# A change to a kernel

A Trainium2 kernel in raw Bass. Each change is traced through the code before it is run; then its result is given, and at the end why.

## The inputs

From the reference program:

~~~python
D_MODEL = 1024
BATCH = 1
SEQ = 256
DEPTH = 2
N_GMLP_GROUPS = 8
GMLP_GROUP_DIM = 64
GMLP_WIDTH = N_GMLP_GROUPS * GMLP_GROUP_DIM
CHUNK = 128
N_SB_HEADS = 8
SB_HEAD_DIM = 64
SB_WIDTH = N_SB_HEADS * SB_HEAD_DIM
SB_BLOCK = 128
EVEN_IN_WIDTH = 2 * GMLP_WIDTH + 3 * SB_WIDTH
EVEN_MIX_WIDTH = GMLP_WIDTH + SB_WIDTH
CONV_WIDTH = D_MODEL
CONV_K = 3
N_GROUPS = 4
EXPERTS_PER_GROUP = 8
N_EXPERTS = N_GROUPS * EXPERTS_PER_GROUP
EXPERT_TOP_K = 2
EXPERT_FF = 512
EPS = 1e-6
N_EVEN = (DEPTH + 1) // 2
N_ODD = DEPTH // 2
kernel_name = "hybrid_gmlp_stickbreak_shortconv_hmoe"
_drawn_inputs = setup_inputs
def setup_inputs(seed: int = 0) -> dict:
    key = jax.random.key(seed)
    ks = jax.random.split(key, 18)
    f32 = jnp.float32
    nrm = lambda k, shape, scale: jax.random.normal(k, shape, f32) * scale
    return {
        "x": jax.random.normal(ks[0], (BATCH, SEQ, D_MODEL), f32),
        "even_w_in": nrm(ks[1], (N_EVEN, D_MODEL, EVEN_IN_WIDTH), D_MODEL ** -0.5),
        "even_w_out": nrm(ks[2], (N_EVEN, EVEN_MIX_WIDTH, D_MODEL), EVEN_MIX_WIDTH ** -0.5),
        "gmlp_w_s": nrm(ks[3], (N_EVEN, N_GMLP_GROUPS, CHUNK, CHUNK), CHUNK ** -0.5),
        "gmlp_b_s": 1.0 + nrm(ks[4], (N_EVEN, N_GMLP_GROUPS, CHUNK), 0.1),
        "gmlp_v_gain": 1.0 + nrm(ks[5], (N_EVEN, N_GMLP_GROUPS, GMLP_GROUP_DIM), 0.05),
        "odd_w_in": nrm(ks[6], (N_ODD, D_MODEL, 3 * CONV_WIDTH), D_MODEL ** -0.5),
        "odd_conv_w": nrm(ks[7], (N_ODD, CONV_K, CONV_WIDTH), CONV_K ** -0.5),
        "odd_w_out": nrm(ks[8], (N_ODD, CONV_WIDTH, D_MODEL), CONV_WIDTH ** -0.5),
        "norm_mix": 1.0 + nrm(ks[9], (DEPTH, D_MODEL), 0.05),
        "norm_ffn": 1.0 + nrm(ks[10], (DEPTH, D_MODEL), 0.05),
        "router_group": nrm(ks[11], (DEPTH, D_MODEL, N_GROUPS), D_MODEL ** -0.5),
        "router_expert": nrm(ks[12], (DEPTH, N_GROUPS, D_MODEL, EXPERTS_PER_GROUP), D_MODEL ** -0.5),
        "w_gate": nrm(ks[13], (DEPTH, N_EXPERTS, D_MODEL, EXPERT_FF), D_MODEL ** -0.5),
        "w_up": nrm(ks[14], (DEPTH, N_EXPERTS, D_MODEL, EXPERT_FF), D_MODEL ** -0.5),
        "w_down": nrm(ks[15], (DEPTH, N_EXPERTS, EXPERT_FF, D_MODEL), EXPERT_FF ** -0.5),
        "norm_final": 1.0 + nrm(ks[16], (D_MODEL,), 0.05),
    }
def setup_inputs(seed=0):
    import zlib
    import numpy as np
    out = dict(_drawn_inputs(seed))
    spreads = {}
    factors = {}
    for name, (base, spread) in spreads.items():
        noise = np.random.default_rng([zlib.crc32(name.encode()), seed]).standard_normal(out[name].shape)
        drawn = base * np.exp(spread * noise) if base else spread * noise
        out[name] = __import__('jax').numpy.asarray(drawn.astype(out[name].dtype))
    for name, factor in factors.items():
        out[name] = (out[name] * factor).astype(out[name].dtype)
    return out
~~~

## The kernel

This version passes the check below. Parts that the changes do not touch are left out, as marked.

~~~python
from contextlib import ExitStack, contextmanager
import concourse.bass as bass
from concourse import mybir
F32 = mybir.dt.float32
F32R = mybir.dt.float32r
I32 = mybir.dt.int32
ALU = mybir.AluOpType
ACT = mybir.ActivationFunctionType
AX_X = mybir.AxisListType.X
P = 128
D = 1024
S = 256
TT = S // P
K = D // P
HK = K // 2
HD = 64
NH = 8
W1 = NH * HD
G = 4
EG = 8
NE = G * EG
FF = 512
CAP = 32
NP = P // CAP
FP = FF // NP
DP = D // NP
CONV = 3
EPS = 1e-6
BIG = 1e30
LINEAR = 40.0
RING = 9
LAG = 2
SLOT = 4096
TRI = 3
TURNS = (NE - 1) // TRI
REST = NE - TURNS * TRI
TRIS = TURNS + 1
CHUNKS = 2
KC = K // CHUNKS
MAX_MORE = (S - 1) // CAP
MAX_TOTAL = 2 * S // CAP
L_EVEN = 0
EARLY = TURNS * TRI
PER_MOE = 3 * NE - 2
L_MOE = [7, 7 + PER_MOE + 8]
L_ODD = 7 + PER_MOE
L_GAIN = L_MOE[1] + PER_MOE
def trunk(nc, x_in, even_w_in, even_w_out, gmlp_w_s, gmlp_b_s, gmlp_v_gain, odd_w_in, odd_conv_w,
          odd_w_out, norm_mix, norm_ffn, router_group, router_expert, w_gate, w_up, w_down,
          norm_final, out):
    with ExitStack() as ctx:
        def sb(name, cols, dt=F32, rows=P):
            return ctx.enter_context(nc.sbuf_tensor(name, [rows, cols], dt))
        def sem(name):
            return ctx.enter_context(nc.semaphore(name))
# ... lines 56 to 61 left out
        x_flat = sb("x", TT * D)
        x = x_flat[:, :].rearrange("p (t d) -> p t d", t=TT)
        hn_flat, hn_halves = sb_halves("hn", TT * D)
        hn = hn_flat[:, :].rearrange("p (t k q) -> p t k q", t=TT, k=K)
        fin = hn_flat[:, :].rearrange("p (t d) -> p t d", t=TT)
# ... lines 67 to 87 left out
        ybuf = m[:, 1024:1024 + 4 * (S + PAD)].rearrange("p (j t) -> p j t", j=4)
        cv = m[:, 2056:3080].rearrange("p (j t) -> p j t", j=4)
        used_m = [0]
        def temp(cols):
            at = used_m[0]
            used_m[0] += cols
            assert used_m[0] <= 3080
            return m[:, at:at + cols]
        xg = temp(K * TRI * CAP).rearrange("p (k c) -> p k c", k=K)
        sel = temp(TT * TRI * CAP).rearrange("p (t c) -> p t c", t=TT)
        wsel = temp(TT * P).rearrange("p (t c) -> p t c", t=TT)
        cmb = temp(TT * P)
        sg = temp(FP)
        hh = temp(FP)
        hhT = temp(P)
        yy = temp(DP)
        lg = temp(TT * (G + NE)).rearrange("p (t e) -> p t e", t=TT)
        TAIL = 6
        ml = temp(TT * (NE + TAIL)).rearrange("p (t e) -> p t e", t=TT)
        mr = temp(TT * (NE + TAIL)).rearrange("p (t e) -> p t e", t=TT)
        top8 = temp(TT * 8).rearrange("p (t e) -> p t e", t=TT)
        pair8 = temp(TT * 8).rearrange("p (t e) -> p t e", t=TT)
        chosen = temp(TT * NE).rearrange("p (t e) -> p t e", t=TT)
        ex = temp(TT * NE).rearrange("p (t e) -> p t e", t=TT)
        rk = temp(TT * NE).rearrange("p (t e) -> p t e", t=TT)
        gs = temp(TT * G).rearrange("p (t g) -> p t g", t=TT)
        pen = temp(TT * G).rearrange("p (t g) -> p t g", t=TT)
        (gmax, gneg, gidx, eneg, gsum, den) = (temp(TT) for _ in range(6))
        over = temp(NE * MAX_MORE).rearrange("p (e r) -> p e r", e=NE)
        more = temp(NE)
        HALO = NE // 2
        sums = [temp(HALO + NE) for _ in range(2)]
        ident, below, upto, nlin, ones, nones, diag = (sb(n, P) for n in (
            "ident", "below", "upto", "nlin", "ones", "nones", "diag"))
        count = sb("count", S)
        rank32 = sb("rank32", NE)
        eps = sb("eps", 1)
        gains = sb("gains", 4 * K)[:, :].rearrange("p (n k) -> p n k", n=4)
        rows = sb("rows", P, rows=28)
        colsT = sb("colsT", 28)
        rgraw = sb("rgraw", 2 * K * G)[:, :].rearrange("p (l k g) -> p l k g", l=2, k=K)
        reraw_flat = sb("reraw", 2 * K * NE)
        reraw = reraw_flat[:, :].rearrange("p (l g k e) -> p l g k e", l=2, g=G, k=K)
        att_out = reraw_flat[:, :].rearrange("p (j t) -> p j t", j=2)
        rw = sb("rw", 2 * K * (G + NE))[:, :].rearrange("p (l k e) -> p l k e", l=2, k=K)
        junk = sb("junk", 16)
        ssq = sb("ssq", TT)
        rstd = sb("rstd", TT)
        ssv = sb("ssv", TT * NH)
        rsv = sb("rsv", TT * NH)
        pos = sb("pos", TT * (NE + 1))
        cw = sb("cw", TT * (NE + 1))
        extra = sb("extra", 2 * NE + 1, I32)
        psum = ctx.enter_context(nc.psum_tensor("psum", [P, 8, 512], F32))
        bank = [psum[:, i, :] for i in range(8)]
        GU, YB, BA, BB = bank[4], bank[5], bank[6], bank[7]
        landed = [sem(f"landed{i}") for i in range(RING)]
        gate_used, out_half = sem("gate_used"), sem("out_half")
# ... lines 146 to 156 left out
        std_ready, rstd_ready = sem("std_ready"), sem("rstd_ready")
# ... lines 158 to 174 left out
        o_ready = sem("o_ready")
# ... lines 176 to 181 left out
        wsel_ready, cmb_turned, cmb_ready = sem("wsel_ready"), sem("cmb_turned"), sem("cmb_ready")
        gu_ready, silu_ready, h_ready = sem("gu_ready"), sem("silu_ready"), sem("h_ready")
        h_turned, hhT_ready, y_ready, yy_ready = sem("h_turned"), sem("hhT_ready"), sem("y_ready"), sem("yy_ready")
        xs = [{n: sem(f"x{n}{l}") for n in (
            "landed", "gate", "sel", "gathered", "xg", "gu", "silu", "h", "turned", "evac", "y", "yy", "done")}
            for l in range(2)]
        block = ctx.enter_context(nc.Block())
        def slot(n):
            return ring[:, (n % RING) * SLOT:(n % RING + 1) * SLOT]
        def wide(n):
            return slot(n).rearrange("p (k f) -> p k f", k=K)
        def tall(n):
            return slot(n).rearrange("p (j d) -> p j d", j=4)
# ... lines 195 to 198 left out
        def used_up(n):
            for l in range(2):
                if L_MOE[l] <= n < L_MOE[l] + PER_MOE:
                    n -= L_MOE[l]
                    if n >= 3 * EARLY:
                        n += 2
                    e, mat = divmod(n, 3)
                    return (gate_used, gu_ready, y_ready)[mat], after(l, e)
            if n < L_MOE[0]:
# ... lines 208 to 214 stand in the diff
            return n - L_EVEN if n < L_MOE[0] else L_MOE[0] - L_EVEN + n - L_ODD
        def wait_landed(eng, n, turns=0):
            eng.wait_ge(landed[n % RING], (turns + (n // RING + (n % RING > 0))) * 16)
        @contextmanager
        def further(eng):
            total = eng.value_load(extra[0:1, 2 * NE:2 * NE + 1], min_val=0, max_val=MAX_TOTAL)
            @contextmanager
            def each():
                with eng.Fori(0, NE) as e:
                    blocks = eng.value_load(extra[0:1, bass.ds(e, 1)], min_val=0, max_val=MAX_MORE)
# ... lines 225 to 233 left out
        def after(l, e):
            return e + (NE * l + 1)
        def rest_entry(l, e):
            return L_MOE[l] + 3 * e - 2
        def after_z(l, e):
            return e + ((NE + 1) * l + 2)
# ... lines 240 to 242 left out
        def _(sp):
            def load(n, src, dst):
                sp.dma_start(dst, src).then_inc(landed[n % RING], 16)
            def fill(n, src, dst):
# ... lines 247 to 249 left out
                if former >= 0:
                    sp.wait_ge(*used_up(former))
# ... lines 252 to 256 left out
            def load_early(l, i):
                w = (w_gate, w_up)[i][l, EARLY].rearrange("(p k) f -> p k f", k=K)
                for half in range(2):
                    sp.dma_start(early[i][half].rearrange("p (k f) -> p k f", k=HK),
                                 w[:, HK * half:HK * (half + 1), :]).then_inc(early_landed[i], 16)
            def expert(l, b, i):
                e = b * TRI + i
                for mat, (w, used) in enumerate(((w_gate, gate_used), (w_up, gu_ready), (w_down, y_ready))):
                    n = L_MOE[l] + 3 * i + mat
                    src = w[l, e].rearrange("(j p) d -> p j d", p=P) if mat == 2 else \
                        w[l, e].rearrange("(p k) f -> p k f", k=K)
                    dst = tall(n) if mat == 2 else wide(n)
                    if isinstance(b, int):
                        if (l, i, mat) == (0, TRI - 1, 1):
                            sp.wait_ge(even_lo, 6)
                            load_early(l, 0)
                        fill(n, src, dst)
                    else:
                        sp.wait_ge(used, after(l, e - TRI) if mat == 0 else after(l, e - TRI))
                        load(n, src, dst)
            def experts(l):
# ... lines 278 to 284 stand in the diff
                with sp.Fori(1, TURNS) as b:
                    for i in range(TRI):
                        expert(l, b, i)
                for e in range(EARLY, NE):
# ... lines 289 to 293 left out
                X = xs[l]
                sp.wait_ge(extra_ready, l + 1)
                with further(sp) as each:
                    with each() as (e, r, n):
                        for mat, w in enumerate((w_gate, w_up, w_down)):
                            sp.wait_ge(X[("done", "gate", "gu")[mat]], n)
                            if mat < 2:
                                src = w[l, e].rearrange("(p k) f -> p k f", k=K)
                                dst = xb.rearrange("p (k f) -> p k f", k=K)
                            else:
                                src = w[l, e].rearrange("(j p) d -> p j d", p=P)
                                dst = xb.rearrange("p (j d) -> p j d", j=4)
                            sp.dma_start(dst, src).then_inc(X["landed"], 16)
            def small_loads():
                sp.dma_start(rows[0:24, :], odd_conv_w[0].rearrange("c (j p) -> (c j) p", p=P)).then_inc(smalls_loaded[2], 16)
                sp.dma_start(rows[24:28, :], gmlp_v_gain[0].rearrange("(j a) d -> j (a d)", a=2)).then_inc(smalls_loaded[3], 16)
                for l in range(2):
                    sp.dma_start(rgraw[:, l], router_group[l].rearrange("(p k) g -> p k g", k=K)).then_inc(smalls_loaded[5], 16)
                    sp.dma_start(reraw[:, l], router_expert[l].rearrange("g (p k) e -> p g k e", k=K)).then_inc(smalls_loaded[6], 16)
            for t in range(TT):
                sp.dma_start(x[:, t, :], x_in[0, t * P:(t + 1) * P, :]).then_inc(x_loaded[t], 16)
            sp.dma_start(gains[:, 0:4:2, :], norm_mix.rearrange("n (p k) -> p n k", k=K)).then_inc(smalls_loaded[0], 16)
            sp.dma_start(gains[:, 1:4:2, :], norm_ffn.rearrange("n (p k) -> p n k", k=K)).then_inc(smalls_loaded[1], 16)
            for n, c in enumerate((2, 3, 4, 1, 0)):
                if n == 0:
                    for half in range(2):
                        ks = slice(HK * half, HK * (half + 1))
                        sp.dma_start(wide(L_EVEN)[:, ks, :], cols(even_w_in[0], c)[:, ks, :]).then_inc(first_landed[half], 16)
# ... lines 322 to 333 left out
            for t in range(TT):
                sp.wait_ge(final_ready, t + 1)
                sp.dma_start(out[0, t * P:(t + 1) * P, :], fin[:, t, :]).then_inc(out_stored, 16)
            sp.wait_ge(out_stored, 16 * TT)
        @block.gpsimd
        def _(pool):
            steps = [0]
            def link(ins):
                steps[0] += 1
                ins.then_inc(pool_step, 1)
                pool.wait_ge(pool_step, steps[0])
# ... lines 345 to 374 left out
        def _(act):
            steps = [0]
            def link(ins):
                steps[0] += 1
                ins.then_inc(act_step, 1)
                act.wait_ge(act_step, steps[0])
# ... lines 381 to 385 left out
            def weight_hi(n, half):
# ... lines 387 to 393 left out
                act.activation(hi_slot(n)[:, c], slot(n)[:, c], ACT.Copy).then_inc(w_hi, 1)
            def roots(n):
                preload(ACT.Sqrt)
                for t in range(TT):
# ... lines 398 to 402 left out
                    act.activation(ssq[:, t:t + 1], ssq[:, t:t + 1], ACT.Sqrt, bias=eps[:, 0:1],
                                   scale=1.0 / D).then_inc(std_ready, 1)
            def norm(n):
# ... lines 406 to 411 left out
                act.activation(hn[:, 1, HK:].rearrange("p k q -> p q k"),
                               x[:, 1, :].rearrange("p (q k) -> p q k", k=K)[:, :, HK:],
                               ACT.Copy, scale=rstd[:, 1:2]).then_inc(hn_act, 1)
# ... lines 415 to 418 left out
                if n % 2 == 0:
                    for j in range(4):
                        act.wait_ge(turned, 4 * n + j + 1)
                        for kk in range(2):
                            k = 2 * j + kk
                            last = act.activation(hT_hi[:, k, :], bank[4 + j][:, kk * S:(kk + 1) * S], ACT.Copy,
                                                  scale=gains[:, n, k:k + 1])
# ... lines 426 to 429 left out
                for j in (1, 3):
                    act.wait_ge(turned, 4 * n + j + 1)
                    for kk in range(2):
                        k = 2 * j + kk
                        last = act.activation(hT[:, k, :], bank[4 + j][:, kk * S:(kk + 1) * S], ACT.Copy,
                                              scale=gains[:, n, k:k + 1])
                    last.then_inc(hT_act, 1)
                preload(ACT.Exp)
            def even():
# ... lines 439 to 443 left out
                for j in range(2):
                    act.wait_ge(q_ready, j + 1)
                    act.activation(qT[:, 2 * j:2 * j + 2, :], bank[j][:, :].rearrange("p (j t) -> p j t", j=2),
                                   ACT.Copy, scale=HD ** -0.5).then_inc(q_taken, 1)
                hi(2)
                hi(3)
                def logs(h0):
                    for h in range(h0, h0 + 4):
                        act.wait_ge(clip_ready, h + 1)
                        ins = act.activation(att[h % 4], att[h % 4], ACT.Exp)
# ... lines 454 to 456 left out
                    for h in range(h0, h0 + 4):
                        act.activation(att[h % 4], att[h % 4], ACT.Ln, bias=1.0).then_inc(ln_ready, 1)
# ... lines 459 to 472 left out
                act.activation(ssv[:, :], ssv[:, :], ACT.Sqrt, bias=eps[:, 0:1], scale=1.0 / HD).then_inc(stdv_ready, 1)
                act.wait_ge(z_ready, NH)
                act.dma_start(ws, gmlp_w_s[0].rearrange("g t s -> t g s")).then_inc(ws_loaded, 16)
                for a in range(2):
                    src = gmlp_b_s[0].rearrange("(j a) t -> a j t", a=2)[a]
                    act.dma_start(bs[64 * a:64 * a + 64], src.partition_broadcast(HD)).then_inc(bs_loaded, 16)
# ... lines 479 to 484 left out
                for j in range(4):
                    act.wait_ge(gate_made, j + 1)
                    act.activation(mix_hi[0][:, j, :], uT[:, j, :], ACT.Copy).then_inc(even_hi, 1)
                act.wait_ge(av_taken, 1)
                act.activation(mix_hi[0][:, 4:6, :], att_out, ACT.Copy).then_inc(even_hi, 1)
                act.wait_ge(av_ready, 2)
                act.activation(mix_hi[0][:, 6:8, :], bank[4][:, :].rearrange("p (j t) -> p j t", j=2),
                               ACT.Copy).then_inc(even_hi, 1)
                hi(6)
            def odd():
# ... lines 495 to 498 left out
                def c_copy(s):
                    if s:
                        act.wait_ge(y_made, 2)
                    for j in range(2):
                        act.wait_ge(pc_ready, 2 * s + j + 1)
                        act.activation(cbuf[:, 2 * j:2 * j + 2, :], bank[j][:, :].rearrange("p (j t) -> p j t", j=2),
                                       ACT.Copy).then_inc(pc_taken, 1)
                def mixer_hi(s):
                    for j in range(2):
                        act.wait_ge(mix_made, 2 * s + j + 1)
                        act.activation(mix_hi[1][:, 4 * s + 2 * j:4 * s + 2 * j + 2, :], cv[:, 2 * j:2 * j + 2, :],
                                       ACT.Copy).then_inc(mix_hi_made, 1)
# ... lines 511 to 513 left out
                hi(3)
                mixer_hi(0)
                hi(4)
                c_copy(1)
                hi(5)
                hi(6)
                mixer_hi(1)
                hi(7)
            def expert(l, e):
                act.wait_ge(gu_ready, after(l, e))
                act.activation(sg, GU[:, 0:FP], ACT.Silu).then_inc(silu_ready, 1)
                act.wait_ge(cmb_turned, after(l, e))
                act.activation(cmb, BB[:, 0:S], ACT.Copy).then_inc(cmb_ready, 1)
                act.wait_ge(h_turned, after(l, e))
                act.activation(hhT, BA[:, 0:P], ACT.Copy).then_inc(hhT_ready, 1)
                act.wait_ge(y_ready, after(l, e))
                act.activation(yy, YB[:, 0:DP], ACT.Copy).then_inc(yy_ready, 1)
            def moe(l):
                act.wait_ge(tops_ready, l + 1)
                for t in range(TT):
                    act.activation(gs[:, t, :], lg[:, t, 0:G], ACT.Exp, bias=gneg[:, t:t + 1], accum_out=gsum[:, t:t + 1])
                    last = act.activation(ex[:, t, :], ml[:, t, 0:NE], ACT.Exp, bias=eneg[:, t:t + 1])
                last.then_inc(exps_ready, 1)
                preload(ACT.Silu)
                with act.Fori(0, TURNS) as b:
                    for i in range(TRI):
                        expert(l, b * TRI + i)
                for i in range(REST):
                    expert(l, TURNS * TRI + i)
                X = xs[l]
                act.wait_ge(extra_ready, l + 1)
                with further(act) as each:
                    with each() as (e, r, n):
                        act.wait_ge(X["gu"], n)
                        act.activation(sg, GU[:, 0:FP], ACT.Silu).then_inc(X["silu"], 1)
                        act.wait_ge(X["turned"], n)
                        act.activation(cmb, BB[:, 0:S], ACT.Copy)
                        act.activation(hhT, BA[:, 0:P], ACT.Copy).then_inc(X["evac"], 1)
                        act.wait_ge(X["y"], n)
                        act.activation(yy, YB[:, 0:DP], ACT.Copy).then_inc(X["yy"], 1)
                    act.wait_ge(X["done"], each.total + 1)
                    preload(ACT.Sqrt)
            norm(0)
            even()
            norm(1)
            moe(0)
            norm(2)
            odd()
# ... lines 562 to 573 stand in the diff
            def link(ins):
                steps[0] += 1
# ... lines 576 to 584 stand in the diff
                    dve.tensor_copy(xt, src).then_inc(x_ready, 1)
            def weight_lo(n, half):
                c = slice(SLOT // 2 * half, SLOT // 2 * (half + 1))
                dve.wait_ge(w_hi, 2 * split_number(n) + half + 1)
                dve.tensor_tensor(lo_slot(n)[:, c], slot(n)[:, c], hi_slot(n)[:, c].bitcast(F32),
                                  ALU.subtract).then_inc(w_lo, 1)
            def norm(n):
# ... lines 592 to 598 stand in the diff
                    dve.wait_ge(std_ready, TT * n + t + 1)
                    dve.reciprocal(rstd[:, t:t + 1], ssq[:, t:t + 1]).then_inc(rstd_ready, 1)
                    dve.wait_ge(rstd_ready, TT * n + t + 1)
                    ks = slice(0, K) if t == 0 else slice(0, HK)
# ... lines 603 to 612 stand in the diff
                        dve.wait_ge(hi_made, 2 * n + j + 1)
                        for kk in range(2):
                            k = 2 * j + kk
                            last = dve.scalar_tensor_tensor(out=hT_lo[n // 2][:, k, :], in0=bank[4 + j][:, kk * S:(kk + 1) * S],
                                                            scalar=gains[:, n, k:k + 1], in1=hT_hi[:, k, :].bitcast(F32),
                                                            op0=ALU.mult, op1=ALU.subtract)
                        last.then_inc(lo_made, 1)
                    weight_lo(L_EVEN if n == 0 else L_ODD, 1)
                    return
                for j in (0, 2):
                    dve.wait_ge(turned, 4 * n + j + 1)
                    dve.tensor_tensor(hT[:, 2 * j:2 * j + 2, :], bank[4 + j][:, :].rearrange("p (k t) -> p k t", k=2),
                                      gains[:, n, 2 * j:2 * j + 2].unsqueeze(2).to_broadcast([P, 2, S]),
                                      ALU.mult).then_inc(hT_dve, 1)
            def even():
                L = L_EVEN
                def lo(i):
                    for half in range(2):
                        weight_lo(L + i, half)
# ... lines 632 to 664 left out
                for t in range(TT):
                    dve.wait_ge(v_gelu, t + 1)
                    link(dve.tensor_tensor(vsq, v[:, t, :], v[:, t, :], ALU.mult))
                    ins = dve.tensor_reduce(ssv[:, NH * t:NH * (t + 1)], vsq.rearrange("p (g c) -> p g c", g=NH),
                                            AX_X, ALU.add)
                    ins.then_inc(ssv_ready, 1) if t == TT - 1 else link(ins)
# ... lines 671 to 714 left out
            def odd():
# ... lines 716 to 725 left out
                def conv(s):
# ... lines 727 to 729 left out
                    for tap in range(CONV):
                        for j in range(4):
                            w = colsT[:, tap * K + 4 * s + j:tap * K + 4 * s + j + 1]
                            src = ybuf[:, j, tap:tap + S]
                            if tap == 0:
                                ins = dve.tensor_scalar(cv[:, j, :], src, w, None, ALU.mult)
                            else:
                                ins = dve.scalar_tensor_tensor(out=cv[:, j, :], in0=src, scalar=w, in1=cv[:, j, :],
# ... lines 738 to 767 left out
            def fillers():
                for lt in (ml[:, :, NE:], pair8[:, :, 2:]):
                    ins = dve.memset(lt, -4 * BIG)
                link(ins)
            def route(l):
# ... lines 773 to 775 left out
                for t in range(TT):
                    ins = dve.scalar_tensor_tensor(out=gs[:, t, :], in0=lg[:, t, 0:G], scalar=gmax[:, t:t + 1],
# ... lines 778 to 780 left out
                for t in range(TT):
                    ins = dve.tensor_scalar(pen[:, t, :], rank32[:, 0:G], gidx[:, t:t + 1], -BIG,
                                            ALU.not_equal, ALU.mult)
                link(ins)
                for t in range(TT):
                    ins = dve.tensor_tensor(ml[:, t, 0:NE].rearrange("p (g e) -> p g e", g=G),
# ... lines 787 to 789 left out
                for t in range(TT):
                    ins = dve.max(top8[:, t, :], ml[:, t, :])
                link(ins)
                link(dve.tensor_copy(pair8[:, :, 0:2], top8[:, :, 0:2]))
                for t in range(TT):
                    ins = dve.match_replace(mr[:, t, :], pair8[:, t, :], ml[:, t, :], -8 * BIG)
# ... lines 796 to 813 left out
            def more_blocks(l):
# ... lines 815 to 823 left out
                while step < NE:
                    src, dst = sums[n % 2], sums[(n + 1) % 2]
# ... lines 826 to 841 left out
            def weigh(l, e):
# ... lines 843 to 847 left out
                last.then_inc(wsel_ready, 1)
# ... lines 849 to 856 left out
            def expert(l, T, i, last_turn=False, last=False):
                e = T * TRI + i
                if i == 0 and not last_turn:
                    select(l, T + 1)
                dve.wait_ge(gu_ready, after(l, e))
                dve.wait_ge(silu_ready, after(l, e))
                dve.tensor_tensor(hh, GU[:, FP:2 * FP], sg, ALU.mult).then_inc(h_ready, 1)
                if i == TRI - 1:
                    gather(l, T + 1)
                if not last:
                    dve.wait_ge(cmb_turned, after(l, e))
                    weigh(l, e + 1)
            def moe(l):
                dve.memset(cmb, 0.0).then_inc(cmb_ready, 1)
                dve.memset(yy, 0.0).then_inc(yy_ready, 1)
# ... lines 872 to 874 left out
                expert_weights(l)
                weigh(l, 0)
                gather(l, 0)
                more_blocks(l)
                with dve.Fori(0, TURNS) as b:
                    for i in range(TRI):
                        expert(l, b, i)
                for i in range(REST):
                    expert(l, TURNS, i, last_turn=True, last=i == REST - 1)
                X = xs[l]
                with further(dve) as each:
                    with each() as (e, r, n):
                        dve.wait_ge(X["done"], n)
                        for t in range(TT):
                            c = at(e, t)
                            ranks = count[:, bass.ds((r + 1) * CAP, CAP)]
                            dve.tensor_scalar(sel[:, t, 0:CAP], ranks, pos[:, bass.ds(c, 1)], None, ALU.is_equal)
                            last = dve.tensor_scalar(wsel[:, t, :].rearrange("p (n c) -> p n c", n=NP),
                                                     ranks.unsqueeze(1).to_broadcast([P, NP, CAP]),
                                                     pos[:, bass.ds(c, 1)], cw[:, bass.ds(c, 1)], ALU.is_equal, ALU.mult)
                        last.then_inc(X["sel"], 1)
                        dve.wait_ge(X["gathered"], n)
                        dve.tensor_tensor(xg[:, :, 0:CAP], BA[:, 0:K * CAP].rearrange("p (k c) -> p k c", k=K),
                                          gains[:, 2 * l + 1, :].unsqueeze(2).to_broadcast([P, K, CAP]),
                                          ALU.mult).then_inc(X["xg"], 1)
                        dve.wait_ge(X["gu"], n)
                        dve.wait_ge(X["silu"], n)
                        dve.tensor_tensor(hh, GU[:, FP:2 * FP], sg, ALU.mult).then_inc(X["h"], 1)
                    dve.wait_ge(X["done"], each.total + 1)
                    dve.tensor_copy(more[:, 0:1], more[:, 0:1])
# ... lines 905 to 908 left out
            even()
            norm(1)
            moe(0)
            norm(2)
# ... lines 913 to 925 stand in the diff
            def norm(n):
                def turn(t):
                    for j in range(4):
                        for kk in range(2):
                            last = pe.transpose(bank[4 + j][:, kk * S + t * P:kk * S + (t + 1) * P],
                                                hn[:, t, 2 * j + kk, :], ident[:, :])
                        if t:
                            last.then_inc(turned, 1)
                pe.wait_ge(hn_dve, TT * n + 1)
                turn(0)
# ... lines 936 to 944 stand in the diff
            def wait_hT(n, k):
                if k % 2 == 0:
                    pe.wait_ge((hT_dve, hT_act)[k // 2 % 2], n - 1 + k // 4 + 1)
            PAIRS = ((0, 0), (0, 1), (1, 0))
# ... lines 949 to 951 left out
            def channels(n, banks, ready):
                l = int(n >= L_ODD)
                first = n in (L_EVEN, L_ODD)
# ... lines 955 to 957 left out
                for ks in ((range(HK), range(HK, K)) if first else (range(K),)):
                    if first:
                        pe.wait_ge(w_lo, 2 * split_number(n) + ks[0] // HK + 1)
                    for c in range(4):
                        for k in ks:
                            if first and c == 0 and k % 2 == 0:
                                pe.wait_ge(lo_made, 4 * l + k // 2 + 1)
                            for a, b in PAIRS:
                                last = pe.matmul(bank[banks[c // 2]][:, (c % 2) * S:(c % 2 + 1) * S],
# ... lines 967 to 980 left out
            def project_out(n, l, wait_rows):
                mix = (mix_hi[l], mix_lo[l])
                for r in range(2):
# ... lines 984 to 987 left out
                    for j, t in order:
# ... lines 989 to 996 left out
                        if r == 1 and j == 3:
                            last.then_inc(o_ready, 1)
                    if r == 0:
                        last.then_inc(out_half, 1)
            def even():
# ... lines 1002 to 1005 left out
                pe.transpose(bank[4][:, 0:28], rows[:, :], ident[0:28, 0:28]).then_inc(cols_turned, 1)
# ... lines 1007 to 1018 left out
                def suffixes(h):
# ... lines 1020 to 1023 left out
                    pe.matmul(b[:, S:S + P], nlin[:, :], a[:, S:S + P], start=False, stop=True,
                              skip_group_check=True).then_inc(s_ready, 1)
# ... lines 1026 to 1070 left out
            def odd():
                L = L_ODD
# ... lines 1073 to 1084 left out
            def gate_up(w_of, block_of, lo):
                for k in range(K):
                    for part in range(NP):
                        last = pe.matmul(GU[CAP * part:CAP * (part + 1), lo:lo + FP], block_of(k),
                                         w_of(k)[:, FP * part:FP * (part + 1)], start=k == 0, stop=k == K - 1)
                return last
            def down(w):
                for f in range(NP):
                    for part in range(NP):
# ... lines 1094 to 1105 stand in the diff
                    last = pe.transpose(BB[:, P * t:P * (t + 1)], wsel[:, t, :], ident[:, :])
                return last
            def turn_h():
                return pe.transpose(BA[:, 0:P], hh, ident[:, :])
            def gather(l, T):
                pe.wait_ge(sel_ready, T + (TRIS * l + 1))
                for q in range(CHUNKS):
                    if q >= 2:
                        pe.wait_ge(xg_ready, after_chunk(l, T, q - 2))
                    b = (BA, BB)[q % 2]
                    for kk in range(KC):
                        for t in range(TT):
                            last = pe.matmul(b[:, kk * TRI * CAP:(kk + 1) * TRI * CAP], hn[:, t, KC * q + kk, :],
                                             sel[:, t, :], start=t == 0, stop=t == TT - 1)
                    last.then_inc(gathered, 1)
            def expert(l, T, i, rest=False):
                e = T * TRI + i
                n, turns = (rest_entry(l, e), 0) if rest else (L_MOE[l] + 3 * i, T)
                block_of = lambda k: xg[:, k, CAP * i:CAP * (i + 1)]
                for mat, used in enumerate((gate_used, gu_ready)):
                    if rest and e == EARLY:
                        pe.wait_ge(early_landed[mat], 32 * (l + 1))
                        halves = [w.rearrange("p (k f) -> p k f", k=HK) for w in early[mat]]
                        w_of = lambda k: halves[k // HK][:, k % HK, :]
                    else:
                        wait_landed(pe, n + mat, turns)
                        w_of = lambda k: wide(n + mat)[:, k, :]
                    gate_up(w_of, block_of, FP * mat).then_inc(used, 1)
                pe.wait_ge(yy_ready, after_z(l, e - 1))
                pe.wait_ge(cmb_ready, after_z(l, e - 1))
                scatter()
                pe.wait_ge(wsel_ready, after(l, e))
                turn_wsel().then_inc(cmb_turned, 1)
                if i == TRI - 1:
                    pe.wait_ge(cmb_ready, after_z(l, e))
                    gather(l, T + 1)
                    pe.wait_ge(xg_ready, after_chunk(l, T + 1, 0))
                pe.wait_ge(h_ready, after(l, e))
                turn_h().then_inc(h_turned, 1)
                pe.wait_ge(hhT_ready, after(l, e))
                wait_landed(pe, n + 2, turns)
                down(tall(n + 2)).then_inc(y_ready, 1)
                if i == TRI - 1:
                    pe.wait_ge(xg_ready, after_chunk(l, T + 1, CHUNKS - 1))
            def moe(l):
# ... lines 1151 to 1164 left out
                    last = pe.matmul(b[:, 2 * NE:3 * NE], ones[:, :], chosen[:, t, :], start=t == 0, stop=t == TT - 1)
                last.then_inc(rank_ready, 1)
                gather(l, 0)
                pe.wait_ge(xg_ready, after_chunk(l, 0, CHUNKS - 1))
                with pe.Fori(0, TURNS) as T:
                    for i in range(TRI):
                        expert(l, T, i)
                for i in range(REST):
                    expert(l, TURNS, i, rest=True)
# ... lines 1174 to 1180 stand in the diff
                    pe.sem_inc(X["done"], 1)
                    with each() as (e, r, n):
                        pe.wait_ge(X["sel"], n)
                        for k in range(K):
                            for t in range(TT):
                                last = pe.matmul(BA[:, CAP * k:CAP * (k + 1)], hn[:, t, k, :], sel[:, t, 0:CAP],
                                                 start=t == 0, stop=t == TT - 1)
                        last.then_inc(X["gathered"], 1)
                        pe.wait_ge(X["xg"], n)
                        for mat in range(2):
                            pe.wait_ge(X["landed"], n * 48 - 16 * (2 - mat))
                            gate_up(lambda k: xw[:, k, :], lambda k: xg[:, k, 0:CAP], FP * mat).then_inc(X[("gate", "gu")[mat]], 1)
                        turn_wsel()
                        pe.wait_ge(X["h"], n)
                        turn_h().then_inc(X["turned"], 1)
                        pe.wait_ge(X["evac"], n)
                        pe.wait_ge(X["landed"], n * 48)
                        down(xt).then_inc(X["y"], 1)
                        pe.wait_ge(X["yy"], n)
                        scatter().then_inc(X["done"], 1)
# ... lines 1201 to 1225 left out
~~~

## The check

Each version is built for the chip and then run in the instruction-level simulator with its race detector on. The run must end, and the outputs must be finite and agree with the reference within bounds. A version can fail by a data race, a semaphore race, a deadlock, NaN or inf, wrong values, a read of memory that it has not written, or a refusal by the build. The simulator fills memory that was never written with NaN and refuses most reads of bytes that still belong to an earlier tile.

## Change 1, to the kernel above

~~~diff
--- before.py
+++ after.py
@@ -208,7 +208,7 @@
                 return ((q_ready, 2), (k_ready, 2), (vv_ready, 2), (v_ready, 2), (u_ready, 2),
                         (out_half, 1), (o_ready, TT))[n - L_EVEN]
             return ((pc_ready, 2), (ph_ready, 2), (pb_ready, 2), (pc_ready, 4), (ph_ready, 4), (pb_ready, 4),
-                    (out_half, 2), (o_ready, 2 * TT + 1))[n - L_ODD]
+                    (out_half, 2), (o_ready, 3 * TT))[n - L_ODD]
         def is_split(n):
             return L_EVEN <= n < L_MOE[0] or L_ODD <= n < L_MOE[1]
         def split_number(n):
@@ -278,7 +278,7 @@
                 for i in range(TRI):
                     expert(l, 0, i)
                 if l == 1:
-                    sp.wait_ge(o_ready, 2 * TT + 1)
+                    sp.wait_ge(o_ready, 3 * TT)
                     load_early(l, 0)
                 sp.wait_ge(logits_ready, l + 1)
                 load_early(l, 1)
@@ -562,12 +562,12 @@
             norm(3)
             moe(1)
             preload(ACT.Sqrt)
-            act.wait_ge(o_ready, 2 * (TT + 1))
             for t in range(TT):
-                ins = act.activation(m[:, D * t:D * (t + 1)].rearrange("p (c d) -> p c d", c=NP), psum[:, 0:NP, DP * t:DP * (t + 1)],
-                                     ACT.Square, accum_out=ssq[:, t:t + 1])
-            link(ins)
-            act.activation(ssq[:, :], ssq[:, :], ACT.Sqrt, bias=eps[:, 0:1], scale=1.0 / D).then_inc(std_ready, 1)
+                act.wait_ge(o_ready, 3 * TT + t + 1)
+                link(act.activation(m[:, D * t:D * (t + 1)].rearrange("p (c d) -> p c d", c=2),
+                                    psum[:, 2 * t:2 * t + 2, :], ACT.Square, accum_out=ssq[:, t:t + 1]))
+                act.activation(ssq[:, t:t + 1], ssq[:, t:t + 1], ACT.Sqrt, bias=eps[:, 0:1],
+                               scale=1.0 / D).then_inc(std_ready, 1)
         @block.vector
         def _(dve):
             steps = [0]
@@ -576,9 +576,8 @@
                 ins.then_inc(dve_step, 1)
                 dve.wait_ge(dve_step, steps[0])
             def update(n, t):
-                dve.wait_ge(o_ready, (TT + 1) * ((n - 1) // 2) + (t + 1 if n % 2 else TT + 1))
-                src = psum[:, 2 * t:2 * t + 2, :] if n % 2 else psum[:, 0:NP, DP * t:DP * (t + 1)]
-                xt = x[:, t, :].rearrange("p (c d) -> p c d", c=2 if n % 2 else NP)
+                dve.wait_ge(o_ready, TT * (n - 1) + t + 1)
+                src, xt = psum[:, 2 * t:2 * t + 2, :], x[:, t, :].rearrange("p (c d) -> p c d", c=2)
                 if n % 2:
                     dve.tensor_tensor(xt, src, xt, ALU.add).then_inc(x_ready, 1)
                 else:
@@ -592,7 +591,6 @@
                 if n == 2:
                     for t in range(TT):
                         update(n, t)
-                    weight_lo(L_ODD, 0)
                 for t in range(TT):
                     if n % 2:
                         update(n, t)
@@ -603,10 +601,11 @@
                     dve.tensor_scalar(hn[:, t, ks].rearrange("p k q -> p q k"),
                                       x[:, t, :].rearrange("p (q k) -> p q k", k=K)[:, :, ks],
                                       rstd[:, t:t + 1], None, ALU.mult).then_inc(hn_dve, 1)
+                if n % 2 == 0:
+                    weight_lo(L_EVEN if n == 0 else L_ODD, 0)
                 if n == 0:
                     dve.wait_ge(smalls_loaded[0], 16)
                     dve.wait_ge(smalls_loaded[1], 16)
-                    weight_lo(L_EVEN, 0)
                     dve.wait_ge(turned, 4)
                 if n % 2 == 0:
                     for j in range(4):
@@ -913,13 +912,13 @@
             odd()
             norm(3)
             moe(1)
-            dve.wait_ge(std_ready, 4 * TT + 1)
-            link(dve.reciprocal(rstd[:, :], ssq[:, :]))
             wait_landed(dve, L_GAIN)
             for t in range(TT):
-                dve.scalar_tensor_tensor(out=fin[:, t, :].rearrange("p (c d) -> p c d", c=NP),
-                                         in0=psum[:, 0:NP, DP * t:DP * (t + 1)], scalar=rstd[:, t:t + 1],
-                                         in1=slot(L_GAIN)[:, 0:D].rearrange("p (c d) -> p c d", c=NP),
+                dve.wait_ge(std_ready, 4 * TT + t + 1)
+                link(dve.reciprocal(rstd[:, t:t + 1], ssq[:, t:t + 1]))
+                dve.scalar_tensor_tensor(out=fin[:, t, :].rearrange("p (c d) -> p c d", c=2),
+                                         in0=psum[:, 2 * t:2 * t + 2, :], scalar=rstd[:, t:t + 1],
+                                         in1=slot(L_GAIN)[:, 0:D].rearrange("p (c d) -> p c d", c=2),
                                          op0=ALU.mult, op1=ALU.mult).then_inc(final_ready, 1)
         @block.tensor
         def _(pe):
@@ -936,9 +935,9 @@
                 if n % 2:
                     pe.wait_ge(x_ready, TT * n)
                     for t in range(TT):
-                        for part in range(NP):
-                            pe.matmul(bank[part][:, DP * t:DP * (t + 1)], ident[:, :], x[:, t, DP * part:DP * (part + 1)],
-                                      start=t == 0, stop=False, skip_group_check=True)
+                        for c in range(2):
+                            pe.matmul(bank[2 * t + c][:, :], ident[:, :], x[:, t, 512 * c:512 * (c + 1)],
+                                      start=True, stop=False, skip_group_check=True)
                 pe.wait_ge(hn_dve, TT * n + 2)
                 pe.wait_ge(hn_act, n + 1)
                 turn(1)
@@ -1094,12 +1093,15 @@
                         last = pe.matmul(YB[CAP * part:CAP * (part + 1), 0:DP], hhT[:, CAP * f:CAP * (f + 1)],
                                          w[:, f, DP * part:DP * (part + 1)], start=f == 0, stop=f == NP - 1)
                 return last
-            def scatter():
+            def scatter(tile_done=None):
                 for t in range(TT):
                     for part in range(NP):
                         r = slice(CAP * part, CAP * (part + 1))
-                        last = pe.matmul(bank[part][:, DP * t:DP * (t + 1)], cmb[r, P * t:P * (t + 1)], yy[r, :],
+                        last = pe.matmul(bank[2 * t + part // 2][:, DP * (part % 2):DP * (part % 2 + 1)],
+                                         cmb[r, P * t:P * (t + 1)], yy[r, :],
                                          start=False, stop=False, skip_group_check=True)
+                    if tile_done is not None:
+                        last.then_inc(tile_done, 1)
                 return last
             def turn_wsel():
                 for t in range(TT):
@@ -1174,7 +1176,7 @@
                 pe.wait_ge(yy_ready, after_z(l, NE - 1))
                 pe.wait_ge(cmb_ready, after_z(l, NE - 1))
                 X = xs[l]
-                scatter().then_inc(o_ready, 1)
+                scatter(tile_done=o_ready)
                 pe.wait_ge(extra_ready, l + 1)
                 with further(pe) as each:
                     xw, xt = xb.rearrange("p (k f) -> p k f", k=K), xb.rearrange("p (j d) -> p j d", j=4)
~~~

### Trace

1. The hunks, in order.
 - `used_up` and `experts`: the `o_ready` threshold for the last odd slot and for `load_early(1, 0)` goes from 5 to `3 * TT` = 6.
 - Scalar tail: one `o_ready` wait per tile (7, 8). The square reads `psum[:, 2*t:2*t+2, :]` and writes `m[:, 1024t:1024t+1024]`; `std_ready` rises once per tile.
 - `update`: one threshold `TT*(n-1)+t+1`, always banks 2t and 2t+1.
 - Vector `norm`: `weight_lo(L_ODD, 0)` moves after the `hn` writes; `weight_lo(L_EVEN, 0)`, already after them, moves ahead of the two `smalls_loaded` waits.
 - Vector tail: a reciprocal per tile, reading banks 2t and 2t+1.
 - Tensor `norm`: the identity matmul writes whole banks `2*t+c`, each with `start=True`.
 - `scatter`: the destination goes from `bank[part]` to `bank[2*t + part//2]`, with an optional increment per tile.
 - The final scatter of `moe` increments `o_ready` twice instead of once.

2. `o_ready` totals. `project_out` increments at `r == 1 and j == 3`; `update` for odd n waited per tile in the passing code, so the count is 2 per mixer. Each `moe` now adds 2. The totals are 2 after even, 4 after moe(0), 6 after odd and 8 after moe(1). `update(1, t)` waits 1, 2; `update(2, t)` waits 3, 4; `update(3, t)` waits 5, 6; the tail waits 7, 8. The two sync-queue waits use 6. Every threshold is reached, and all increments come from one engine. `used_up` for the even slots keeps `(o_ready, TT)` = 2, still right.

3. Can a tile be read before the extra blocks have added to it? `scatter(tile_done=o_ready)` precedes `with further(pe)`. The scalar and vector `moe` both contain `wait_ge(X["done"], each.total + 1)` inside `further`, before `update(2, ...)` and before the tail. With extras, the last extra scatter raises `done`, so the reads follow it. The inside of `further` is partly left out; the printed wait covers that path. Extra scatters pass no `tile_done`, so they do not disturb the count.

4. Identity preload. The tile geometry is x `[128, t, 1024]`, with 512 fp32 per c, exactly one 2 KiB bank. Banks 0..3 correspond to (t,c) = (0,0), (0,1), (1,0), (1,1). Each bank receives one full write, so `start=True` clears no other group's bits. Before, two tiles shared a bank and `start=t == 0` was needed; now it is not. `pe.wait_ge(x_ready, TT * n)` is 2 for n=1 and 6 for n=3. `update` makes two increments per n from 1, so both are met and the vector reads of banks 0..3 are over.

5. Scatter columns. For t=0, parts 0..3 go to (bank 0, 0:256), (bank 0, 256:512), (bank 1, 0:256), (bank 1, 256:512). For t=1 they go to banks 2 and 3 likewise. This matches x columns `DP*part` under `512*c`, so the numbers agree with `update` and the tail. `start=False` accumulates on bits set by the preload.

6. Which part of the array does each scatter matmul use? The operands are `cmb[r, ...]` and `yy[r, :]` with `r = slice(CAP * part, CAP * (part + 1))`. They contract 32 partitions starting at 0, 32, 64 and 96. The row group follows the operands' start partition, so parts 0..3 are four row tiles, each with 128 output columns over all four quadrants. The Trainium skill, in its TensorE page, says matmuls in distinct row groups run concurrently, starting about 4 ns apart.

7. In the old code part p wrote only `bank[p]`, so four concurrent row tiles wrote four banks. Part 3 of tile 0 and part 0 of tile 1 were in different banks too. In the new code part 0 and part 1 are consecutive, both write bank `2*t`, and no wait stands between them. Does a different column range save them? The Trainium skill's PSUM page says that different row tiles cannot access one bank at the same time, that software must synchronize them, and that two such writes of one tiling mode into one bank × quadrant raise the collision error at four or more fp32 columns. Here the width is 256 columns and all four quadrants are shared. In-order start and completion on this queue does not prevent overlap of the two streams.

8. Could something else separate them? Part 0 and part 1 are neighbours inside `for part in range(NP)`; nothing but the next matmul's weight load comes between, and that load targets a different row group, so it can be pulled ahead. The increment `tile_done` comes only after part 3. The pair repeats for parts 2 and 3 in bank `2t+1`, in every `scatter()` of both layers: 33 calls per layer even without extras, beginning with expert 0 of moe(0). The conflict stands.

9. Do the other multi-part matmuls share this? `gate_up` and `down` contract 128 partitions and place outputs at `CAP*part`. Those are column tiles in different quadrants, which may share a bank.

10. Scalar tail over live buffers. At `o_ready` = 7, tile 1's scatter may still read `cmb` and `yy`. Offsets in `m`: xg 0..768, sel ..960, wsel ..1216, cmb 1216..1472, then sg, hh, hhT to 1856, yy 1856..2112. The t=0 square writes 0..1024, clear of `cmb` and `yy`; wsel's last transposes precede the scatter on the tensor queue. The t=1 square writes 1024..2048 after value 8. Closed by the two thresholds.

11. Tail banks and statistics. The scalar engine reading banks 2, 3 while the vector engine reads banks 0, 1 uses different banks. `std_ready` stands at 8 after four norms; the tail makes it 9 and 10, which the vector waits match. `link` orders each square before its root and each reciprocal before its use.

12. Moved `weight_lo`. Its wait is `w_hi`, produced by the scalar engine. Delaying it for `L_ODD` lets `hn_dve` fire sooner, and `turned` needs `hn_dve` and `hn_act`, not `w_lo`. The scalar lines issuing `weight_hi` are left out; nothing printed makes them wait on `w_lo`.

13. Weighing: counts, columns and dependency waits hold. The one fault is the unordered pair of row-tile writes into one bank in `scatter`, present from the first expert on every schedule. A checker modelling bank conflicts should stop there. Values would be right if it treated the tensor queue as strictly serial, which is the residual chance of a pass. The forecast is a PSUM bank conflict.

Verdict before the run: it fails with a data race (chance of passing: 30 in 100).

### Result

The version failed with a data race.

~~~text
PsumBankConflict: PSUM bank conflict (core 0): PE WRITE(psum) and the earlier PE WRITE(psum) both use PSUM bank 0, partitions 0-31, and nothing orders them: the earlier instruction is PE instruction #699 and engine PE is only synchronized with PE instructions through #634. PSUM collision: two Tensor Engine matmuls from different row tiles (stationary operands at SBUF partitions 0 and 32, tiling mode 32x128) write the same PSUM bank quadrant (partitions 0-127 and 0-127) without ordering. The PE array runs different row tiles of one tiling mode concurrently; on trn2 this is NRT error 1004 (PSUM_COLLISION) at 4 or more fp32 columns per matmul and silently wrong sums at 1-2 columns.
Prior Instruction I-2784 :  PE Matmult wait:S[cmb_ready]>=R[PE_tmp_2780] out=[dt.float32@psum_set:[[4096, 128], [1, 256]]] in=[dt.float32@m_set+1856:[[5128, 32], [1, 256]], dt.float32@m_set+1216:[[5128, 32], [1, 128]]] start_tensor_calc=False stop_tensor_calc=False tile_size=(32, 128) tile_position=(0, 0) 
Current Instruction I-2785 :  PE Matmult out=[dt.float32@psum_set+256:[[4096, 128], [1, 256]]] in=[dt.float32@m_set+165952:[[5128, 32], [1, 256]], dt.float32@m_set+165312:[[5128, 32], [1, 128]]] start_tensor_calc=False stop_tensor_calc=False tile_size=(32, 128) tile_position=(32, 0) 
~~~

## Trying a fix

Steps 6 to 8 found it: I-2784 and I-2785 are parts 0 and 1 of tile 0, reading SBUF rows from 0 and 32 and writing bank 0 at columns 0 and 256. The new destination line needs completion ordering between parts sharing a bank; returning to `bank[part]` would undo the per-tile layout.

~~~diff
--- before.py
+++ after.py
@@ -181,8 +181,9 @@
         sel_ready, gathered, xg_ready = sem("sel_ready"), sem("gathered"), sem("xg_ready")
         wsel_ready, cmb_turned, cmb_ready = sem("wsel_ready"), sem("cmb_turned"), sem("cmb_ready")
+        half_scattered = sem("half_scattered")
         gu_ready, silu_ready, h_ready = sem("gu_ready"), sem("silu_ready"), sem("h_ready")
         h_turned, hhT_ready, y_ready, yy_ready = sem("h_turned"), sem("hhT_ready"), sem("y_ready"), sem("yy_ready")
         xs = [{n: sem(f"x{n}{l}") for n in (
-            "landed", "gate", "sel", "gathered", "xg", "gu", "silu", "h", "turned", "evac", "y", "yy", "done")}
+            "landed", "gate", "sel", "gathered", "xg", "gu", "silu", "h", "turned", "evac", "y", "yy", "half", "done")}
             for l in range(2)]
         block = ctx.enter_context(nc.Block())
@@ -1094,13 +1095,18 @@
                                          w[:, f, DP * part:DP * (part + 1)], start=f == 0, stop=f == NP - 1)
                 return last
-            def scatter(tile_done=None):
-                for t in range(TT):
-                    for part in range(NP):
-                        r = slice(CAP * part, CAP * (part + 1))
-                        last = pe.matmul(bank[2 * t + part // 2][:, DP * (part % 2):DP * (part % 2 + 1)],
-                                         cmb[r, P * t:P * (t + 1)], yy[r, :],
-                                         start=False, stop=False, skip_group_check=True)
-                    if tile_done is not None:
-                        last.then_inc(tile_done, 1)
+            def scatter(half, count, tile_done=None):
+                for side in range(2):
+                    if side == 1:
+                        pe.wait_ge(half, count)
+                    for t in range(TT):
+                        for part in range(side, NP, 2):
+                            r = slice(CAP * part, CAP * (part + 1))
+                            last = pe.matmul(bank[2 * t + part // 2][:, DP * side:DP * (side + 1)],
+                                             cmb[r, P * t:P * (t + 1)], yy[r, :],
+                                             start=False, stop=False, skip_group_check=True)
+                        if side == 1 and tile_done is not None:
+                            last.then_inc(tile_done, 1)
+                    if side == 0:
+                        last.then_inc(half, 1)
                 return last
             def turn_wsel():
@@ -1136,5 +1142,5 @@
                 pe.wait_ge(yy_ready, after_z(l, e - 1))
                 pe.wait_ge(cmb_ready, after_z(l, e - 1))
-                scatter()
+                scatter(half_scattered, after_z(l, e - 1))
                 pe.wait_ge(wsel_ready, after(l, e))
                 turn_wsel().then_inc(cmb_turned, 1)
@@ -1177,5 +1183,5 @@
                 pe.wait_ge(cmb_ready, after_z(l, NE - 1))
                 X = xs[l]
-                scatter(tile_done=o_ready)
+                scatter(half_scattered, after_z(l, NE - 1), tile_done=o_ready)
                 pe.wait_ge(extra_ready, l + 1)
                 with further(pe) as each:
@@ -1200,5 +1206,5 @@
                         down(xt).then_inc(X["y"], 1)
                         pe.wait_ge(X["yy"], n)
-                        scatter().then_inc(X["done"], 1)
+                        scatter(X["half"], n).then_inc(X["done"], 1)
             pe.wait_ge(consts_ready, 1)
             norm(0)
~~~

Each half writes four distinct banks, and the wait orders parts 0 and 2 before parts 1 and 3. The `cmb_ready` or `X["yy"]` chain orders successive scatters. Counts match: 33 per layer give `after_z`, and extras use their own semaphore with `n`. Tile increments still follow all four parts. Three more semaphores and expression registers are modest risks; the moved `weight_lo(L_ODD, 0)` and the tail, untested behind the first fault, are the main ones. Chance of passing: 85 in 100.

The patched version passed the check.

The run confirms that each `scatter` split by one completion wait, with the printed counts, passes the check; the patched version was not run on a chip. The patch cures the fault: parts 0 and 2 finish before parts 1 and 3 start. It gives up overlap between the two halves, and tile 0's increment now follows half of tile 1's matmuls. The moved `weight_lo` and the per-tile tail passed only as part of the whole. For the extra blocks, the count `n` is set in the omitted lines of `further`, so the new wait on `X["half"]` rests on `n` rising by one per extra block, as the printed waits on `X["gathered"]` and `X["yy"]` also require; nothing printed shows how many extra blocks the run had.

## Why change 1 failed

The deciding rule is on the Trainium skill's PSUM page: different row tiles of one tiling mode must not write one bank × quadrant at the same time, software has to order them, and disjoint columns do not help. Before the change, `bank[part]` protected these lines by giving each row tile its own bank.

A chip would be harmed: the page records error 1004 for such writes at four or more columns, and here there are 256. This kernel on a chip: not run.

The trace in hindsight. Steps 6 and 7 decided it, and step 8 ruled out any other order between the two parts. Its 33 scatters per layer recount as 32 experts plus the final one, the count that the waits of the patched version use.

Step 3 leaned on the partly omitted body of `further`, and step 12 on the omitted scalar lines around `weight_hi`. The patched version keeps both parts of the change and passed, so neither brought a second fault in the checked run; the omitted lines themselves stay unread. The residual doubt in step 13, a checker that treats the tensor queue as strictly serial, is settled by the message: it does not.

To carry over. When matmul outputs are remapped to other PSUM banks, take each matmul's row tile from its operands' start partition and contraction height, and check that no two different row tiles of one tiling mode write one bank × quadrant unless the first write is known to be complete before the second starts, even at disjoint columns.
